# A change to a kernel

A Trainium2 kernel in raw Bass. Each change is traced through the code before it is run; then its result is given, and at the end why.

## The inputs

From the reference program:

~~~python
D_MODEL = 1024
BATCH = 1
SEQ = 2048
DEPTH = 1
DEC_BATCH = 8
DEC_SEQ = 8
PAST_LEN = 8192
PAGE_SIZE = 128
N_HEADS_A = 4
DK = 64
DV = 2 * DK
ROT = DK // 4
ROPE_THETA = 500000.0
A_WIDTH = N_HEADS_A * DV
QK_WIDTH = N_HEADS_A * 2 * DK
B_WIDTH = D_MODEL - A_WIDTH
N_GROUPS_B = 4
C_B = B_WIDTH // N_GROUPS_B
CHUNK = 128
IN_WIDTH = 2 * QK_WIDTH + A_WIDTH + 2 * B_WIDTH
N_EXPERT_GROUPS = 4
EXPERTS_PER_GROUP = 8
N_EXPERTS = N_EXPERT_GROUPS * EXPERTS_PER_GROUP
TOP_K = 2
D_EXPERT = 512
EXPERT_BLOCK = 128
Q_BLOCK = 128
EPS = 1e-6
NEG = -1e30
kernel_name = "hymba_diffattn_chunkgmlp_hmoe_step"
_drawn_inputs = setup_inputs
def setup_inputs(seed: int = 0) -> dict:
    key = jax.random.key(seed)
    ks = jax.random.split(key, 32)
    n_pages = PAST_LEN // PAGE_SIZE
    n_used = DEC_BATCH * n_pages
    n_pool = n_used + n_used // 4
    f32 = jnp.float32
    def nrm(k, shape, s):
        return jax.random.normal(k, shape, f32) * s
    def gain(k, shape):
        return 1.0 + 0.1 * jax.random.normal(k, shape, f32)
    page_table = jax.random.permutation(ks[4], n_pool)[:n_used].reshape(DEC_BATCH, n_pages).astype(jnp.int32)
    return {
        "x_prompt": nrm(ks[0], (BATCH, SEQ, D_MODEL), 1.0),
        "x_sample": nrm(ks[1], (DEC_BATCH, DEC_SEQ, D_MODEL), 1.0),
        "cache_k": nrm(ks[2], (DEPTH, n_pool, PAGE_SIZE, N_HEADS_A, 2, DK), 1.0),
        "cache_v": nrm(ks[3], (DEPTH, n_pool, PAGE_SIZE, N_HEADS_A, DV), 1.0),
        "page_table": page_table,
        "c_prompt": nrm(ks[5], (BATCH, D_MODEL), 1.0),
        "c_sample": nrm(ks[6], (DEC_BATCH, D_MODEL), 1.0),
        "w_ada": nrm(ks[7], (DEPTH, D_MODEL, 6 * D_MODEL), D_MODEL ** -0.5),
        "b_ada": nrm(ks[8], (DEPTH, 6 * D_MODEL), 0.02),
        "g_norm1": gain(ks[9], (DEPTH, D_MODEL)),
        "w_in": nrm(ks[10], (DEPTH, D_MODEL, IN_WIDTH), D_MODEL ** -0.5),
        "lam_p": nrm(ks[11], (DEPTH, 4, DK), 0.1),
        "g_attn": gain(ks[12], (DEPTH, N_HEADS_A, DV)),
        "g_v": gain(ks[13], (DEPTH, B_WIDTH)),
        "w_s": nrm(ks[14], (DEPTH, N_GROUPS_B, CHUNK, CHUNK), CHUNK ** -0.5),
        "b_s": gain(ks[15], (DEPTH, N_GROUPS_B, CHUNK)),
        "g_mlp": gain(ks[16], (DEPTH, B_WIDTH)),
        "w_out": nrm(ks[17], (DEPTH, D_MODEL, D_MODEL), D_MODEL ** -0.5),
        "g_norm2": gain(ks[18], (DEPTH, D_MODEL)),
        "w_router_g": nrm(ks[19], (DEPTH, D_MODEL, N_EXPERT_GROUPS), D_MODEL ** -0.5),
        "b_router_g": nrm(ks[20], (DEPTH, N_EXPERT_GROUPS), 0.01),
        "w_router_e": nrm(ks[21], (DEPTH, D_MODEL, N_EXPERTS), D_MODEL ** -0.5),
        "b_router_e": nrm(ks[22], (DEPTH, N_EXPERTS), 0.01),
        "w_exp_gate": nrm(ks[23], (DEPTH, N_EXPERTS, D_MODEL, D_EXPERT), D_MODEL ** -0.5),
        "w_exp_up": nrm(ks[24], (DEPTH, N_EXPERTS, D_MODEL, D_EXPERT), D_MODEL ** -0.5),
        "w_exp_down": nrm(ks[25], (DEPTH, N_EXPERTS, D_EXPERT, D_MODEL), D_EXPERT ** -0.5),
        "g_final": gain(ks[26], (D_MODEL,)),
    }
def setup_inputs(seed=0):
    import zlib
    import numpy as np
    out = dict(_drawn_inputs(seed))
    spreads = {}
    factors = {'b_router_g': 3.659, 'b_router_e': 4.988}
    for name, (base, spread) in spreads.items():
        noise = np.random.default_rng([zlib.crc32(name.encode()), seed]).standard_normal(out[name].shape)
        drawn = base * np.exp(spread * noise) if base else spread * noise
        out[name] = __import__('jax').numpy.asarray(drawn.astype(out[name].dtype))
    for name, factor in factors.items():
        out[name] = (out[name] * factor).astype(out[name].dtype)
    return out
~~~

## The kernel

This version passes the check below. Parts that the changes do not touch are left out, as marked.

~~~python
import math
from contextlib import ExitStack
import numpy as np
import concourse.bass as bass
from concourse import mybir
F32 = mybir.dt.float32
I32 = mybir.dt.int32
ALU = mybir.AluOpType
ACT = mybir.ActivationFunctionType
AX = mybir.AxisListType
ds = bass.ds
P = 128
D = 1024
KD = D // P
SEQ = 2048
NT = SEQ // P
DB, DQ = 8, 8
ST = DB * DQ
# ... lines 19 to 34 left out
NTOK = SEQ + ST
UNIT = 64
NU = (2 * NTOK + NE * (UNIT - 1)) // UNIT
# ... lines 38 to 43 stand in the diff
W_IN_ORDER = (4, 3, 0, 1, 2)
SURE_BLOCKS = -(-2 * NTOK // P // 2) * 2
MOD_SHIFT1, MOD_GAIN1, MOD_GATE1, MOD_SHIFT2, MOD_GAIN2, MOD_GATE2 = range(6)
def waited(eng, sem, value):
    if not isinstance(value, int) or value > 0:
        eng.wait_ge(sem, value)
def stage_semaphore(nc, used, name):
    used.append(nc.alloc_semaphore(name=name))
    return used[-1]
class Chain:
    def __init__(self, eng, sem, base=0):
        self.eng, self.sem, self.base, self.n = eng, sem, base, 0
    def step(self, ins):
        ins.then_inc(self.sem, 1)
        self.n += 1
    def wait(self):
        self.eng.wait_ge(self.sem, self.base + self.n)
# ... lines 61 to 63 left out
def modulation_inputs(nc, ctx, mem):
    def sb(name, shape):
        return ctx.enter_context(nc.sbuf_tensor(name, shape, F32))
    def sem(name):
# ... lines 68 to 79 stand in the diff
        "b_in": [sem(f"b_ada_in{r}") for r in range(ADA_RING)],
    }
def load_ada_chunk(sp, io, m, c):
    cols = slice(c * 512, (c + 1) * 512)
    r = c % ADA_RING
    sp.dma_start(m["w_ring"][r], io["w_ada"][0].rearrange("(k p) n -> p k n", p=P)[:, :, cols]).then_inc(m["w_in"][r], 16)
    sp.dma_start(m["b_rows"][0:32, r, :], io["b_ada"][:, cols].broadcast_to([32, 512])).then_inc(m["b_in"][r], 16)
def load_w_in(sp, io, mem, c):
    cols = slice(c * 512, (c + 1) * 512)
    sp.dma_start(mem["w_in"][:, :, cols], io["w_in"][0].rearrange("(k p) n -> p k n", p=P)[:, :, cols])\
        .then_inc(mem["w_in_loaded"][c], 16)
def modulation(nc, io, mod_dram, mem, m, small):
    with ExitStack() as ctx:
        def sb(name, shape, dt=F32):
            return ctx.enter_context(nc.sbuf_tensor(name, shape, dt))
        def sem(name):
# ... lines 96 to 107 stand in the diff
        ps_m = ctx.enter_context(nc.psum_tensor("mod_ps_m", [P, 2, 512], F32))
        ps_s = ctx.enter_context(nc.psum_tensor("mod_ps_s", [P, 2, 512], F32))
# ... lines 110 to 118 left out
        with nc.Block() as block:
            @block.sync
            def _(sp):
                sp.dma_start(c_rows[0:1, :], io["c_prompt"]).then_inc(c_in, 16)
                sp.dma_start(c_rows[1:NC9, :], io["c_sample"]).then_inc(c_in, 16)
# ... lines 124 to 131 stand in the diff
                    load_ada_chunk(sp, io, m, c)
                load_w_in(sp, io, mem, W_IN_ORDER[0])
            @block.tensor
            def _(pe):
                pe.wait_ge(silu_done, 1)
                for k in range(KD):
                    last = pe.transpose(ps_t[:, k, 0:NC9], c_silu[:, k * P:(k + 1) * P], ident[0:NC9, 0:NC9])
                last.then_inc(ct_done, 1)
                pe.wait_ge(ct_ready, 1)
                for c in range(CH + 1):
                    if c < CH:
# ... lines 143 to 145 left out
                        for k in range(KD):
                            g = 32 * (k % 4)
                            last = pe.matmul(ps_m[g:g + 32, c % 2, :], c_T[:, k, :], w_ring[c % ADA_RING][:, k, :],
                                             start=(k < 4), stop=(k >= KD - 4), skip_group_check=True)
                        last.then_inc(row_done, 1)
                    if c >= 1:
# ... lines 152 to 155 left out
                        pe.matmul(ps_s[0:ROWS, b, :], sel[:], m_row[:, b, :], start=True, stop=True).then_inc(spread_done, 1)
            @block.scalar
            def _(act):
# ... lines 159 to 161 left out
                for c in range(CH):
                    act.wait_ge(spread_ready, c + 1)
                    part, half = c // 2, c % 2
                    act.dma_start(mod_dram[part, :, half * 512:(half + 1) * 512], spread[:, c % 4, :]).then_inc(stored[c % 4], 16)
                for r in range(4):
                    act.wait_ge(stored[r], 16 * (CH // 4))
            @block.vector
            def _(dve):
                nc.vector.memset(c_T[:], 0.0).then_inc(zeroed, 1)
# ... lines 171 to 174 left out
                nc.vector.tensor_copy(c_T[:, :, 0:NC9], ps_t[:, :, 0:NC9]).then_inc(ct_ready, 1)
                for c in range(CH + 1):
                    if c < CH:
# ... lines 178 to 182 left out
                                                ALU.add).then_inc(row_ready, 1)
                    if c >= 1:
# ... lines 185 to 194 stand in the diff
                            nc.vector.tensor_copy(spread[:, j % 4, :], ps_s[0:ROWS, j % 2, :]).then_inc(spread_ready, 1)
def prompt_mod(dram, part):
    return dram["mod"][part, 0:1, :].broadcast_to([P, D])
def sample_mod(dram, part):
    return dram["mod"][part, 1:1 + ST, :]
def front(nc, io, out, dram, mem):
    with ExitStack() as ctx:
        def sb(name, shape, dt=F32):
            return ctx.enter_context(nc.sbuf_tensor(name, shape, dt))
        def sem(name):
            return stage_semaphore(nc, used, name)
        ident, used = mem["ident"], mem["used_semaphores"]
        w = mem["w_in"]
        kT, V = mem["kT"], mem["V"]
# ... lines 209 to 215 left out
        hT = sb("hT", [P, KD, P])
# ... lines 217 to 231 left out
        tr = ctx.enter_context(nc.psum_tensor("tr", [P, 8, P], F32))
        mix = ctx.enter_context(nc.psum_tensor("mix", [P, GB, P], F32))
        ZQ, ZK, ZV, ZU, ZG = range(5)
# ... lines 235 to 262 left out
        kT_ready = sem("kT_ready")
        obT_ready = sem("obT_ready")
        k_out = sem("k_out")
        v_out = sem("v_out")
        cv_out = sem("cv_out")
# ... lines 268 to 277 stand in the diff
            @block.sync
            def _(sp):
                sp.dma_start(gain[0:ST, :], sample_mod(dram, MOD_GAIN1)).then_inc(par_in, 16)
                sp.dma_start(shift[0:ST, :], sample_mod(dram, MOD_SHIFT1)).then_inc(par_in, 16)
                sp.dma_start(g_v[:], io["g_v"].broadcast_to([P, BW])).then_inc(par_in, 16)
                sp.dma_start(g_mlp[:], io["g_mlp"].broadcast_to([P, BW])).then_inc(par_in, 16)
# ... lines 284 to 290 stand in the diff
                        if p is None:
                            sp.dma_start(gain[:], prompt_mod(dram, MOD_GAIN1)).then_inc(par_p_in, 16)
                            sp.dma_start(shift[:], prompt_mod(dram, MOD_SHIFT1)).then_inc(par_p_in, 16)
                        sp.sem_inc(held_sp, 1)
                        sp.dma_start(x[:], io["x_prompt"][0, ds(nxt * P, P), :]).then_inc(x_in, 16)
                each_tile(sp, step)
            @block.gpsimd
            def _(pool):
                def step(n, p, R, last):
                    if p is not None:
                        pool.wait_ge(qk_ready, n + 1)
                        pool.sem_inc(held_pool, 1)
                        pool.dma_start(out["k_prompt"][ds(p * P, P), :], qk[:, QKW:2 * QKW]).then_inc(k_out, 16)
                        pool.wait_ge(v_ready, n + 1)
                        pool.sem_inc(held_pool, 1)
                        pool.dma_start(out["v_prompt"][ds(p * P, P), :], V[:, ds(p, 1), :]).then_inc(v_out, 16)
                        pool.wait_ge(qT_ready, n + 1)
                        pool.sem_inc(held_pool, 1)
                        pool.dma_start(dram["qT"][ds(p, 1)], qT[:]).then_inc(q_out, 16)
                        pool.wait_ge(obT_ready, n + 1)
                        pool.sem_inc(held_pool, 1)
                        pool.dma_start(dram["obT"][ds(p, 1)], obT[:]).then_inc(ob_out, 16)
                        pool.wait_ge(k_out, (n + 1) * 16)
                        pool.wait_ge(v_out, (n + 1) * 16)
                        pool.wait_ge(q_out, n * 16)
                        pool.wait_ge(ob_out, n * 16)
                    else:
                        pool.wait_ge(vn_ready, 1)
                        pool.dma_start(out["cv_sample"], vn[0:ST, :]).then_inc(cv_out, 16)
                        pool.wait_ge(qk_ready, 1)
                        pool.dma_start(out["k_sample"], qk[0:ST, QKW:2 * QKW]).then_inc(k_out, 16)
                        pool.wait_ge(v_ready, 1)
                        pool.dma_start(out["v_sample"], V_new[:]).then_inc(v_out, 16)
                        pool.wait_ge(cv_out, 16)
                        pool.wait_ge(k_out, 16)
                        pool.wait_ge(v_out, 16)
                each_tile(pool, step)
            @block.tensor
            def _(pe):
                def transpose_h(n, R):
                    pe.wait_ge(h_ready, n + 1)
                    for k in range(KD):
                        last = pe.transpose(z[:, ZQ + k // 4, (k % 4) * P:(k % 4) * P + R], h[0:R, k * P:(k + 1) * P],
                                            ident[0:R, 0:R])
# ... lines 335 to 340 stand in the diff
                            waited(pe, gv_ready, n)
                        if c == ZU:
                            waited(pe, u_ready, n)
                        if c == ZV:
                            waited(pe, v_ready, n)
                        if who == 0:
                            pe.wait_ge(mem["w_in_loaded"][c], 16)
                        for k in range(KD):
# ... lines 349 to 354 stand in the diff
                            for g in range(GB):
                                last = pe.matmul(mix[0:R, g, :], wsT[who][0:R, g, 0:R], vn[0:R, g * P:(g + 1) * P],
                                                 start=True, stop=True)
                            last.then_inc(mix_done, 1)
                    if not last_tile:
                        pe.wait_ge(qk_ready, n + 1)
# ... lines 361 to 366 stand in the diff
                    pe.wait_ge(ob_ready, n + 1)
                    for b in range(GB):
                        last = pe.transpose(mix[:, b, 0:R], ob[0:R, b * P:(b + 1) * P], ident[0:R, 0:R])
                    last.then_inc(obT_done, 1)
# ... lines 371 to 373 left out
            def _(act):
# ... lines 375 to 378 left out
                def hT_copy(n, R):
                    act.wait_ge(hT_done, n + 1)
                    nc.scalar.activation(hT[:, :, 0:R],
                                         z[:, ZQ:ZQ + 2, :].rearrange("p a (b r) -> p (a b) r", r=P)[:, :, 0:R],
                                         ACT.Copy).then_inc(hT_ready, 1)
                def step(n, p, R, last):
                    act.wait_ge(z_done[ZG], n + 1)
                    nc.scalar.activation(gv[0:R, :], z[0:R, ZG, :], ACT.Gelu_apprx_tanh).then_inc(gv_ready, 1)
                    act.wait_ge(z_done[ZU], n + 1)
                    waited(act, ob_ready, n)
                    nc.scalar.activation(u[0:R, :], z[0:R, ZU, :], ACT.Gelu_apprx_tanh).then_inc(u_ready, 1)
                    root(gv_ss, gv_std, n, R, 0, GB, P)
                    act.wait_ge(z_done[ZK], n + 1)
                    waited(act, qkT_done, n)
                    waited(act, k_out, 16 * n)
                    nc.scalar.activation(qk[0:R, :], z[0:R, ZQ:ZQ + 2, :].rearrange("p a b -> p (a b)"),
                                         ACT.Copy).then_inc(qk_copied, 1)
                    if not last:
                        root(x_ss, x_std, n + 1, P, 4, 1, D)
                    act.wait_ge(z_done[ZV], n + 1)
                    act.sem_inc(held_act, 1)
                    dst = V_new[:] if p is None else V[:, ds(p, 1), :]
                    nc.scalar.activation(dst, z[0:R, ZV, :], ACT.Copy).then_inc(v_ready, 1)
                    root(ob_ss, ob_std, n, R, 16, GB, P)
                    if not last:
                        hT_copy(n + 1, P)
                    act.wait_ge(qkT_done, n + 1)
                    waited(act, q_out, 16 * (n - 1))
                    nc.scalar.activation((qT_new if p is None else qT)[:, :, 0:R], tr[:, 0:4, 0:R],
                                         ACT.Copy).then_inc(qT_ready, 1)
                    dst = kT_new[:] if p is None else kT[:, :, ds(p * P, P)]
                    nc.scalar.activation(dst, tr[:, 4:8, 0:R], ACT.Copy).then_inc(kT_ready, 1)
                    act.wait_ge(obT_done, n + 1)
# ... lines 412 to 420 stand in the diff
                v = nc.vector
                def norm_x(n, R, chain):
                    dve.wait_ge(x_in, 16 * (n + 1))
                    if isinstance(n, int) and n == 1:
# ... lines 425 to 432 left out
                def group_norm(src, dst, gains, R, s, ss, std, done, n, chain):
# ... lines 434 to 440 left out
                    v.tensor_tensor(dst[0:R, :], sq[0:R, :], gains[0:R, :], ALU.mult).then_inc(done, 1)
                def step(n, p, R, last):
                    who = int(p is not None)
                    chain = Chain(dve, own, n * LINKS + 2)
# ... lines 445 to 450 stand in the diff
                    tab = rope_at(n, R)
                    chain.step(v.tensor_tensor(r1[0:R], zz[:, :, 0:hr].unsqueeze(2).to_broadcast([R, 16, 2, hr]),
                                               tab(0), ALU.mult))
                    chain.link(v.tensor_tensor(r2[0:R], zz[:, :, hr:ROT].unsqueeze(2).to_broadcast([R, 16, 2, hr]),
                                               tab(1), ALU.mult))
# ... lines 456 to 461 stand in the diff
                    dve.wait_ge(mix_done, n + 1)
                    dve.wait_ge(u_ready, n + 1)
                    waited(dve, obT_done, n)
                    for g in range(GB):
                        chain.step(v.scalar_tensor_tensor(out=u[0:R, g * P:(g + 1) * P], in0=mix[0:R, g, :],
                                                          scalar=bs[who][0:R, g:g + 1], in1=u[0:R, g * P:(g + 1) * P],
                                                          op0=ALU.add, op1=ALU.mult))
# ... lines 469 to 478 stand in the diff
def constants():
    f = np.float32
    inv = (f(500000.0) ** (-np.arange(0, ROT, 2, dtype=f) / f(ROT))).astype(f)
    pos = np.zeros((NT + 1, P), f)
    pos[0, :ST] = PAST + np.arange(ST) % DQ
    pos[1:] = np.arange(SEQ).reshape(NT, P)
# ... lines 485 to 489 left out
    sel = np.zeros((P, 1 + ST), f)
    for j in range(4):
        sel[32 * j, 0] = 1
        sel[32 * j + 1 + s // DQ, 1 + s] = 1
# ... lines 494 to 506 left out
    return {
# ... lines 508 to 511 left out
        "c_sel": sel,
# ... lines 513 to 520 left out
        "c_tok": (np.arange(P)[:, None] + np.array([SEQ] + [P * i for i in range(NT)])[None, :]).astype(f),
# ... lines 522 to 538 left out
def attention_order():
    steps, heads = DB * STEPS, NT * H
# ... lines 541 to 588 left out
def attention(nc, io, dram, mem):
    with ExitStack() as ctx:
        def sb(name, shape, dt=F32):
            return ctx.enter_context(nc.sbuf_tensor(name, shape, dt))
        def sem(name):
            return stage_semaphore(nc, mem["used_semaphores"], name)
# ... lines 595 to 597 left out
        NG = NT // 4
# ... lines 599 to 601 left out
        ident = mem["ident"]
        kT, V = mem["kT"], mem["V"]
# ... lines 604 to 691 left out
        def wait_turned(eng, *what):
            m = turn_at[what]
            eng.wait_ge(bank_turned[m % BANKS], m // BANKS + 1)
        def wait_bank_free(eng, *what):
            m = turn_at[what]
            waited(eng, bank_kept[m % BANKS], m // BANKS)
        def wait_kept(eng, *what):
            m = turn_at[what]
            eng.wait_ge(bank_kept[m % BANKS], m // BANKS + 1)
# ... lines 701 to 708 left out
        head_of = [g for g in range(NT * H) for _ in range(chunks(g))]
        def pages(eng, cache, layout, ring, n, u, arrived):
            for j in range(PS):
                page = eng.value_load(table[0:1, ds(n * PS + j, 1)], min_val=0, max_val=cache.shape[1] - 1)
                eng.dma_start(ring[:, u, j, :], cache[0, ds(page, 1)].rearrange(layout)).then_inc(arrived[u], 16)
        with nc.Block() as block:
            @block.sync
            def _(sp):
# ... lines 717 to 726 left out
                def load_q(i):
                    waited(sp, c_done, chunk_at(4 * (i - 1)) if i >= 2 else 0)
                    sp.dma_start(q[:, i % 2], dram["qT"][i]).then_inc(q_in[i % 2], 16)
                def store_o(i):
                    sp.wait_ge(po_kept, 4 * (i + 1))
                    sp.dma_start(dram["o"][i], o[:, i % 2, :]).then_inc(o_out[i % 2], 16)
# ... lines 733 to 736 left out
                for what, *where in order:
                    if what == "load_k":
                        load_k(*where)
                    elif what == "load_q":
                        load_q(*where)
                    elif what == "store_o":
# ... lines 743 to 745 left out
                for u in range(2):
                    sp.wait_ge(o_out[u], 16 * (NT // 2))
# ... lines 748 to 756 left out
            def _(pe):
                pe.wait_ge(q_made, 2)
                for b in range(DB):
                    for h in range(H):
                        last = pe.matmul(ps_s[32 * h:32 * h + 32, b * ST:(b + 1) * ST], q_all[:, b, h, :], kT_new[:, h, :],
                                         start=True, stop=True, skip_group_check=True)
                last.then_inc(new_done, 1)
                pe.wait_ge(e_new, DB)
                for b in range(DB):
                    last = pe.transpose(ps_pT_new[0:ST, b, :], probs_new[:, b, :], ident[:])
                last.then_inc(pT_new_done, 1)
                pe.wait_ge(pT_new_kept, 1)
                for b in range(DB):
                    for h in range(H):
                        last = pe.matmul(ps_o_new[32 * h:32 * h + 32, b, :], pT_new[:, b, 32 * h:32 * h + 32],
                                         V_new[:, h * DV:(h + 1) * DV], start=True, stop=True, skip_group_check=True)
                last.then_inc(pv_new, 1)
                pe.wait_ge(o_new_kept, 1)
                def turn_k(n, h):
# ... lines 776 to 778 left out
                    for j in range(PS):
                        last = pe.transpose(turned("turn_k", n, h)[:, j * P:(j + 1) * P],
                                            k_ring[:, n % K_RING, j, h * P:(h + 1) * P], ident[:])
# ... lines 782 to 1038 left out
def project(nc, io, dram, mem):
    with ExitStack() as ctx:
        def sb(name, shape, dt=F32):
            return ctx.enter_context(nc.sbuf_tensor(name, shape, dt))
        def sem(name):
            return ctx.enter_context(nc.semaphore(name))
        NR = NEG_G + NE
        T = NT + 1
        ident, eps = mem["ident"], mem["eps"]
# ... lines 1048 to 1102 left out
        with nc.Block() as block:
            @block.sync
            def _(sp):
                def load(k):
                    u = k % 2
                    if k:
                        if k >= 3:
                            sp.wait_ge(o_used, k - 2)
                        sp.dma_start(o[:, u, :], dram["o"][k - 1]).then_inc(o_in[u], 16)
                        if k >= 3:
                            sp.wait_ge(w_done, k - 1)
                        sp.dma_start(obT[:, u], dram["obT"][k - 1]).then_inc(ob_in[u], 16)
# ... lines 1115 to 1118 left out
                sp.dma_start(g_attn[:], io["g_attn"].rearrange("o h e -> o (h e)").broadcast_to([P, AW])).then_inc(gains_in, 16)
                for half in range(2):
                    cols = slice(half * 512, (half + 1) * 512)
                    sp.dma_start(w_out[:, :, cols], io["w_out"][0].rearrange("(k p) n -> p k n", p=P)[:, :, cols])\
                        .then_inc(w_out_in[half], 16)
                load(0)
                for dst, part in ((gate1, MOD_GATE1), (gain2, MOD_GAIN2), (shift2, MOD_SHIFT2)):
                    sp.dma_start(dst[0:ST, 0, :], sample_mod(dram, part)).then_inc(mods_in, 16)
                    sp.dma_start(dst[:, 1, :], prompt_mod(dram, part)).then_inc(mods_in, 16)
                load(1)
                sp.dma_start(b_r[:, 0:NEG_G], io["b_router_g"].broadcast_to([P, NEG_G])).then_inc(router_in, 16)
                sp.dma_start(b_r[:, NEG_G:], io["b_router_e"].broadcast_to([P, NE])).then_inc(router_in, 16)
# ... lines 1131 to 1136 left out
            def _(pool):
                nc.gpsimd.memset(zeros[:], 0.0).then_inc(zeroed, 1)
                pool.wait_ge(zeroed, 1)
                for k in range(T):
# ... lines 1141 to 1147 left out
                    pool.dma_start(dram["x2"][at, :], x2[0:R, u, :]).then_inc(x2_out[u], 16)
                    pool.wait_ge(h2_ready, k + 1)
                    pool.dma_start(dram["h2"][at, :], h2[0:R, u, :]).then_inc(h2_out[u], 16)
# ... lines 1151 to 1155 left out
            def _(pe):
# ... lines 1157 to 1163 left out
                def mix(k, half):
                    u, R = k % 2, rows(k)
                    if k == 0:
                        pe.wait_ge(w_out_in[half], 16)
# ... lines 1168 to 1292 left out
def routing(nc, io, mem, r):
    with ExitStack() as ctx:
        def sb(name, shape, dt=F32):
            return ctx.enter_context(nc.sbuf_tensor(name, shape, dt))
        def sem(name):
            return ctx.enter_context(nc.semaphore(name))
# ... lines 1299 to 1302 left out
        before = sb("before", [P, P])
# ... lines 1304 to 1329 left out
        late = sb("rt_late", [P, 2, T])
# ... lines 1331 to 1336 left out
        half = sb("rt_half", [P, 1])
# ... lines 1338 to 1497 left out
def experts(nc, io, dram, mem, r):
    with ExitStack() as ctx:
        def sb(name, shape, dt=F32):
            return ctx.enter_context(nc.sbuf_tensor(name, shape, dt))
        def sem(name):
            return ctx.enter_context(nc.semaphore(name))
        ident = mem["ident"]
# ... lines 1505 to 1547 left out
        with nc.Block() as block:
            @block.sync
            def _(sp):
# ... lines 1551 to 1571 left out
                def store_y(b, u):
                    sp.wait_ge(y_kept, b + 1)
                    sp.sem_inc(held_sp, 1)
                    sp.dma_start(dram["y"][ds(b * P, P), :], y[:, u, :]).then_inc(y_out[u], 16)
                def step(b, u, i):
                    load_g(b)
                    load_u(b)
                    if not isinstance(b, int) or b >= 3:
                        store_y(b - 3, 1 - u)
                    if not isinstance(b, int) or b >= 1:
                        load_d(b - 1)
# ... lines 1583 to 1602 left out
            def _(pe):
# ... lines 1604 to 1608 left out
                def wide(n, w):
                    for k in range(KD):
                        for s in range(2):
                            rows = slice(UNIT * s, UNIT * (s + 1))
                            last = pe.matmul(ps_gu[rows, n, :], xT[:, k, rows], w[:, s, k, :],
                                             start=(k == 0), stop=(k == KD - 1), skip_group_check=True)
# ... lines 1615 to 1623 left out
                def turn_h(b):
                    pe.wait_ge(hh_ready, b + 1)
                    for k in range(KF):
                        last = pe.transpose(ps_h[:, k, :], hh[:, k * P:(k + 1) * P], ident[:])
                    last.then_inc(hT_done, 1)
                def down(b, u, i):
# ... lines 1630 to 1633 left out
                    for half in range(2):
                        for k in range(KF):
                            for s in range(2):
                                rows = slice(UNIT * s, UNIT * (s + 1))
                                last = pe.matmul(ps_y[rows, half, :], hT[:, k, rows], wd[:, s, k, half * 512:(half + 1) * 512],
                                                 start=(k == 0), stop=(k == KF - 1), skip_group_check=True)
                    last.then_inc(y_done, 1)
                def step(b, u, i):
                    gate_up(b, u, i)
                    turn_x(b + 1, 1 - u, i + u)
                    if not (isinstance(b, int) and b == 0):
                        down(b - 1, 1 - u, i + u - 1)
                    turn_h(b)
# ... lines 1647 to 1649 left out
            def _(act):
# ... lines 1651 to 1661 left out
                def step(b, u, i):
                    silu(b)
                    keep_x(b + 1)
                    if not (isinstance(b, int) and b == 0):
                        keep_y(b - 1, 1 - u, i + u - 1)
# ... lines 1667 to 1670 left out
                def step(b, u, i):
                    waited(dve, hT_done, b)
                    dve.wait_ge(up_done, b + 1)
                    dve.wait_ge(sg_ready, b + 1)
                    nc.vector.tensor_tensor(hh[:], ps_gu[:, 1, :], sg[:], ALU.mult).then_inc(hh_ready, 1)
                    dve.wait_ge(hT_done, b + 1)
                    nc.vector.tensor_copy(hT[:], ps_h[:]).then_inc(hT_kept, 1)
                each_block(dve, step, lambda pairs: None)
def combine(nc, io, out, dram, mem, r):
    with ExitStack() as ctx:
        def sb(name, shape, dt=F32):
            return ctx.enter_context(nc.sbuf_tensor(name, shape, dt))
        def sem(name):
            return ctx.enter_context(nc.semaphore(name))
# ... lines 1685 to 1695 left out
        held_sp, held_pool, held_act, held_dve = (sem(f"c_held_{e}") for e in ("sp", "pool", "act", "dve"))
# ... lines 1697 to 1706 left out
        def each_tile(eng, step):
            for n in range(RING):
                step(n, n, 0)
            with eng.Fori(1, NT // RING - 1) as i:
                for u in range(RING):
                    step(RING * i + u, u, i)
            for n in range(NT - RING, NT + 1):
                step(n, n % RING, n // RING)
        def is_sample(n):
            return isinstance(n, int) and n == NT
        with nc.Block() as block:
            @block.sync
            def _(sp):
                sp.dma_start(gate2[:, 0, :], prompt_mod(dram, MOD_GATE2)).then_inc(par_in, 16)
                sp.dma_start(gate2[0:ST, 1, :], sample_mod(dram, MOD_GATE2)).then_inc(par_in, 16)
                sp.dma_start(g_final[:], io["g_final"].rearrange("(o d) -> o d", o=1).broadcast_to([P, D])).then_inc(par_in, 16)
                def load(n, u, i):
                    waited(sp, out_ready, n - RING + 1)
                    sp.sem_inc(held_sp, 1)
                    if is_sample(n):
                        sp.dma_start(x[0:ST, u, :], dram["x2"][SEQ:NTOK, :]).then_inc(x_in[u], 16)
                    else:
                        sp.dma_start(x[:, u, :], dram["x2"][ds(n * P, P), :]).then_inc(x_in[u], 16)
                each_tile(sp, load)
            @block.gpsimd
            def _(pool):
                def gather(n, u, i):
# ... lines 1734 to 1736 left out
                    for k, dst in ((0, ya), (1, yb)):
# ... lines 1738 to 1741 left out
                        pool.indirect_dma_start(dst[:, u, :], None, dram["y"][:, :],
# ... lines 1743 to 1745 left out
            def _(act):
# ... lines 1747 to 1766 left out
                def step(n, u, i):
                    if not is_sample(n):
                        scale(n + 1, (u + 1) % RING, i + (u == RING - 1))
                    root(n, u)
                    if not (isinstance(n, int) and n == 0):
                        store(n - 1, (u - 1) % RING)
                scale(0, 0, 0)
                each_tile(act, step)
                store(NT, 0)
                for u in range(RING):
                    act.wait_ge(stored[u], 16 * (NT // RING + (u == 0)))
            @block.vector
            def _(dve):
# ... lines 1780 to 1798 left out
                def step(n, u, i):
                    c = Chain(dve, own, (LINKS + 1) * n - (0 if isinstance(n, int) and n == 0 else 1))
                    mix(n, u, i, c)
                    if not (isinstance(n, int) and n == 0):
                        finish(n - 1, (u - 1) % RING, i - (u == 0), c)
                dve.wait_ge(par_in, 48)
                each_tile(dve, step)
                finish(NT, 0, NT // RING, Chain(dve, own, (LINKS + 1) * (NT + 1) - 1))
def small_inputs(nc, ctx, mem):
    def sb(name, shape):
        return ctx.enter_context(nc.sbuf_tensor(name, shape, F32))
# ... lines 1810 to 1817 left out
def load_small(nc, eng, io, mem, w):
    def load(dst, src):
        eng.dma_start(dst, src).then_inc(w["in"], 16)
# ... lines 1821 to 1828 left out
    load(w["lam_rows"][:], io["lam_p"].broadcast_to([P, 4, DK]))
    load(mem["rope"][:], io["c_rope"])
def setup(nc, mem, w):
    with ExitStack() as ctx:
        def sb(name, shape, dt=F32):
            return ctx.enter_context(nc.sbuf_tensor(name, shape, dt))
        def sem(name):
            return stage_semaphore(nc, mem["used_semaphores"], name)
        ident = mem["ident"]
# ... lines 1838 to 1851 left out
        with nc.Block() as block:
# ... lines 1853 to 1878 left out
            def _(pe):
                pe.wait_ge(masked, 1 + GB)
                for g in range(GB):
                    pe.transpose(pt[:, g, :], ws[:, g, :], ident[:])
                    last = pe.transpose(pts[0:ST, g * ST:(g + 1) * ST], ws_s[:, g, :], ident[0:ST, 0:ST])
                last.then_inc(turned, 1)
def program(nc, io, out):
    def scratch(name, shape):
        return nc.dram_tensor(name, shape, F32).ap()
    dram = {
        "mod": scratch("scratch_mod", [6, 1 + ST, D]),
        "qT": scratch("scratch_qT", [NT, P, H, P]),
        "o": scratch("scratch_o", [NT, P, AW]),
        "obT": scratch("scratch_obT", [NT, P, GB, P]),
# ... lines 1893 to 1896 left out
    with ExitStack() as ctx:
        def sb(name, shape, dt=F32, ctx=ctx):
            return ctx.enter_context(nc.sbuf_tensor(name, shape, dt))
        ident = sb("ident", [P, P])
        mem = {
            "ident": ident,
            "eps": sb("eps", [P, 1]),
            "lam": sb("lam", [P, 1]),
            "lg": sb("router_logits", [P, NT + 1, NEG_G + NE]),
            "w_in_loaded": [ctx.enter_context(nc.semaphore(f"w_in_loaded{c}")) for c in range(INW // 512)],
# ... lines 1907 to 1910 left out
        with ExitStack() as attn:
            mem["kT"] = sb("kT", [P, H, SEQ], ctx=attn)
            mem["V"] = sb("V", [P, NT, AW], ctx=attn)
# ... lines 1914 to 1916 left out
            with ExitStack() as proj:
                mem["w_in"] = sb("w_in_sb", [P, KD, INW], ctx=proj)
                mem["rope"] = sb("rope", [P, NT + 1, 2, 2, ROT // 2], ctx=proj)
                mem["wsT_p"] = sb("wsT_p", [P, GB, P], ctx=proj)
# ... lines 1921 to 1926 stand in the diff
                    modulation(nc, io, dram["mod"], mem, m, small)
                    setup(nc, mem, small)
                front(nc, io, out, dram, mem)
            attention(nc, io, dram, mem)
        nc.clear_and_free_semaphores(mem["used_semaphores"])
        nc.all_engine_barrier()
        project(nc, io, dram, mem)
        routed = {
            "gate": sb("gate_weights", [P, 2, NT + 1]),
            "dest": sb("dest_rows", [P, 2, NT + 1], I32),
# ... lines 1937 to 1942 left out
        experts(nc, io, dram, mem, routed)
        combine(nc, io, out, dram, mem, routed)
_INS = ["x_prompt", "x_sample", "cache_k", "cache_v", "page_table", "c_prompt", "c_sample", "w_ada", "b_ada", "g_norm1",
        "w_in", "lam_p", "g_attn", "g_v", "w_s", "b_s", "g_mlp", "w_out", "g_norm2", "w_router_g", "b_router_g",
        "w_router_e", "b_router_e", "w_exp_gate", "w_exp_up", "w_exp_down", "g_final"]
_OUTS = {
    "y_prompt": ((SEQ, D), (1, SEQ, D)),
    "y_sample": ((ST, D), (DB, DQ, D)),
    "k_prompt": ((SEQ, QKW), (1, 1, SEQ, H, 2, DK)),
    "v_prompt": ((SEQ, AW), (1, 1, SEQ, H, DV)),
# ... lines 1953 to 1964 left out
    io, out = {}, {}
    for name, a in arrays.items():
        io[name] = nc.dram_tensor(name, a.shape, _mybir.dt.from_np(a.dtype), kind="ExternalInput").ap()
# ... lines 1968 to 1972 left out
~~~

## The check

Each version is built for the chip and then run in the instruction-level simulator with its race detector on. The run must end, and the outputs must be finite and agree with the reference within bounds. A version can fail by a data race, a semaphore race, a deadlock, NaN or inf, wrong values, a read of memory that it has not written, or a refusal by the build. The simulator fills memory that was never written with NaN and refuses most reads of bytes that still belong to an earlier tile.

## Change 1, to the kernel above

~~~diff
--- before.py
+++ after.py
@@ -38,6 +38,8 @@
 NPAIR = -(-NU // 4)
 NB = 2 * NPAIR
 ADA_RING = 4
+ADA_FIRST = 4
+ADA_LATE = 12 - ADA_FIRST
 PS = 4
 STEPS = NPG // PS
 K_RING, V_RING = 2, 3
@@ -68,12 +70,11 @@
         return stage_semaphore(nc, mem["used_semaphores"], name)
     return {
         "c_rows": sb("c_rows", [1 + DB, D]),
-        "sel": sb("sel", [P, 1 + ST]),
         "w_ring": [x.rearrange("p (k n) -> p k n", k=KD)
                    for place in (mem["kT"][:].rearrange("p h t -> p (h t)"), mem["V"][:].rearrange("p t e -> p (t e)"))
                    for x in (place[:, 0:KD * 512], place[:, KD * 512:])],
         "b_rows": sb("b_ada_rows", [P, ADA_RING, 512]),
-        "gains": sb("mod_gains", [1 + ST, 2, D]),
+        "gains": sb("mod_gains", [1 + ST, D]),
         "c_in": sem("c_in"),
         "g_in": sem("mod_g_in"),
         "w_in": [sem(f"w_ada_in{r}") for r in range(ADA_RING)],
@@ -96,12 +97,11 @@
             return stage_semaphore(nc, mem["used_semaphores"], name)
         NC9 = 1 + DB
         ROWS = 1 + ST
-        CH = 6 * D // 512
-        ident, sel = mem["ident"], m["sel"]
+        CH = ADA_FIRST
+        ident, sel, c_T = mem["ident"], mem["sel"], mem["c_T"]
         c_rows, w_ring, b_rows, gains = m["c_rows"], m["w_ring"], m["b_rows"], m["gains"]
         c_in, g_in, w_in, b_in = m["c_in"], m["g_in"], m["w_in"], m["b_in"]
         c_silu = sb("c_silu", [NC9, D])
-        c_T = sb("c_T", [P, KD, 32])
         m_row = sb("mod_row", [P, 2, 512])
         spread = sb("mod_spread", [ROWS, 4, 512])
         ps_t = ctx.enter_context(nc.psum_tensor("mod_ps_t", [P, KD, 16], F32))
@@ -124,8 +124,7 @@
                 sp.dma_start(ident[:], io["c_ident"]).then_inc(c_in, 16)
                 sp.dma_start(sel[:], io["c_sel"]).then_inc(c_in, 16)
                 load_ada_chunk(sp, io, m, 0)
-                sp.dma_start(gains[:, 0, :], io["g_norm1"].broadcast_to([ROWS, D])).then_inc(g_in, 16)
-                sp.dma_start(gains[:, 1, :], io["g_norm2"].broadcast_to([ROWS, D])).then_inc(g_in, 16)
+                sp.dma_start(gains[:], io["g_norm1"].broadcast_to([ROWS, D])).then_inc(g_in, 16)
                 for c in range(1, CH):
                     waited(sp, row_done, c - ADA_RING + 1)
                     waited(sp, row_ready, c - ADA_RING + 1)
@@ -185,10 +184,10 @@
                         j = c - 1
                         part, half = j // 2, j % 2
                         dve.wait_ge(spread_done, j + 1)
-                        dve.wait_ge(g_in, 32)
+                        dve.wait_ge(g_in, 16)
                         waited(dve, stored[j % 4], 16 * (j // 4))
-                        if part in (MOD_GAIN1, MOD_GAIN2):
-                            g = gains[:, part // 3, half * 512:(half + 1) * 512]
+                        if part == MOD_GAIN1:
+                            g = gains[:, half * 512:(half + 1) * 512]
                             nc.vector.scalar_tensor_tensor(out=spread[:, j % 4, :], in0=ps_s[0:ROWS, j % 2, :], scalar=1.0,
                                                            in1=g, op0=ALU.add, op1=ALU.mult).then_inc(spread_ready, 1)
                         else:
@@ -268,10 +267,31 @@
         q_out = sem("q_out")
         ob_out = sem("ob_out")
         own = sem("front_dve_own")
+        ROWS = 1 + ST
+        UPPER = SEQ // 2
+        w_late = V[:, NT // 2:, :]
+        b_late = kT[:, 0, UPPER:UPPER + 512]
+        late_row = kT[:, 0, UPPER + 512:]
+        late_out = kT[0:ROWS, 1, UPPER:].rearrange("p (a n) -> p a n", a=2)
+        g_late = kT[0:ROWS, 2, UPPER:]
+        ps_row = tr[:, 0:4, :].rearrange("p b t -> p (b t)")
+        ps_spread = tr[0:ROWS, 4:8, :].rearrange("p b t -> p (b t)")
+        late_w_in = sem("late_w_in")
+        late_b_in = sem("late_b_in")
+        late_g_in = sem("late_g_in")
+        late_zeroed = sem("late_zeroed")
+        late_row_done = sem("late_row_done")
+        late_row_ready = sem("late_row_ready")
+        late_spread_done = sem("late_spread_done")
+        late_spread_ready = sem("late_spread_ready")
+        late_stored = [sem("late_stored0"), sem("late_stored1")]
+        def late(p):
+            return p if isinstance(p, int) and p < ADA_LATE else None
         def each_tile(eng, step):
             step(0, None, ST, False)
-            step(1, 0, P, False)
-            with eng.Fori(1, NT - 1) as p:
+            for p in range(ADA_LATE):
+                step(p + 1, p, P, False)
+            with eng.Fori(ADA_LATE, NT - 1) as p:
                 step(p + 1, p, P, False)
             step(NT, NT - 1, P, True)
         with nc.Block() as block:
@@ -284,7 +304,19 @@
                 sp.dma_start(x[0:ST, :], io["x_sample"].rearrange("b q d -> (b q) d")).then_inc(x_in, 16)
                 for c in W_IN_ORDER[1:]:
                     load_w_in(sp, io, mem, c)
+                sp.dma_start(g_late, io["g_norm2"].broadcast_to([ROWS, D])).then_inc(late_g_in, 16)
+                sp.wait_ge(late_zeroed, 2)
+                def load_late(j):
+                    cols = slice((ADA_FIRST + j) * 512, (ADA_FIRST + j + 1) * 512)
+                    waited(sp, late_row_done, j)
+                    sp.dma_start(w_late, io["w_ada"][0].rearrange("(k p) n -> p k n", p=P)[:, :, cols]).then_inc(late_w_in, 16)
+                    waited(sp, late_row_ready, j)
+                    sp.dma_start(b_late[0:32], io["b_ada"][:, cols].broadcast_to([32, 512])).then_inc(late_b_in, 16)
                 def step(n, p, R, last):
+                    if p is None:
+                        load_late(0)
+                    elif late(p) is not None and p + 1 < ADA_LATE:
+                        load_late(p + 1)
                     if not last:
                         sp.wait_ge(h_ready, n + 1)
                         nxt = 0 if p is None else p + 1
@@ -335,6 +367,7 @@
                     last.then_inc(hT_done, 1)
                 def step(n, p, R, last_tile):
                     who = int(p is not None)
+                    j = late(p)
                     pe.wait_ge(hT_ready, n + 1)
                     for c in (ZG, ZU, ZQ, ZK, ZV):
                         if c == ZG:
@@ -349,6 +382,17 @@
                             last = pe.matmul(z[0:R, c, :], hT[:, k, 0:R], w[:, k, c * 512:(c + 1) * 512],
                                              start=(k == 0), stop=(k == KD - 1))
                         last.then_inc(z_done[c], 1)
+                        if c == ZG and j is not None:
+                            pe.wait_ge(late_w_in, 16 * (j + 1))
+                            pe.wait_ge(kT_ready, n)
+                            for k in range(KD):
+                                g = 32 * (k % 4)
+                                last = pe.matmul(ps_row[g:g + 32, :], mem["c_T"][:, k, :], w_late[:, k, :],
+                                                 start=(k < 4), stop=(k >= KD - 4), skip_group_check=True)
+                            last.then_inc(late_row_done, 1)
+                        if c == ZQ and j is not None:
+                            pe.wait_ge(late_row_ready, j + 1)
+                            pe.matmul(ps_spread, mem["sel"][:], late_row, start=True, stop=True).then_inc(late_spread_done, 1)
                         if c == ZK:
                             pe.wait_ge(vn_ready, n + 1)
                             waited(pe, obT_ready, n)
@@ -361,6 +405,8 @@
                         transpose_h(n + 1, P)
                     pe.wait_ge(qk_ready, n + 1)
                     waited(pe, kT_ready, n)
+                    if j is not None:
+                        pe.wait_ge(late_spread_ready, j + 1)
                     for b in range(8):
                         last = pe.transpose(tr[:, b, 0:R], qk[0:R, b * P:(b + 1) * P], ident[0:R, 0:R])
                     last.then_inc(qkT_done, 1)
@@ -412,9 +458,16 @@
                     waited(act, ob_out, 16 * (n - 1))
                     nc.scalar.activation((obT_new if p is None else obT)[:, :, 0:R], mix[:, :, 0:R],
                                          ACT.Copy).then_inc(obT_ready, 1)
+                    if late(p) is not None:
+                        part, half = (ADA_FIRST + p) // 2, p % 2
+                        act.wait_ge(late_spread_ready, p + 1)
+                        act.dma_start(dram["mod"][part, :, half * 512:(half + 1) * 512], late_out[:, p % 2, :])\
+                            .then_inc(late_stored[p % 2], 16)
                 root(x_ss, x_std, 0, ST, 4, 1, D)
                 hT_copy(0, ST)
                 each_tile(act, step)
+                for place in range(2):
+                    act.wait_ge(late_stored[place], 16 * (ADA_LATE // 2))
             LINKS = 14
             @block.vector
             def _(dve):
@@ -445,6 +498,8 @@
                     waited(dve, cv_out, 16 if not isinstance(n, int) or n else 0)
                     dve.wait_ge(gv_ready, n + 1)
                     group_norm(gv, vn, g_v, R, 0, gv_ss, gv_std, vn_ready, n, chain)
+                    if late(p) is not None:
+                        add_late_bias(p)
                     dve.wait_ge(qk_copied, n + 1)
                     zz = qk[0:R, :].rearrange("p (m d) -> p m d", d=DK)
                     hr = ROT // 2
@@ -456,6 +511,8 @@
                     v.tensor_tensor(qk[0:R, :].rearrange("p (m d) -> p m d", d=DK)[:, :, 0:ROT],
                                     r1[0:R].rearrange("p m t j -> p m (t j)"), r2[0:R].rearrange("p m t j -> p m (t j)"),
                                     ALU.add).then_inc(qk_ready, 1)
+                    if late(p) is not None:
+                        keep_late(p)
                     if not last:
                         dve.wait_ge(hT_done, n + 1)
                         norm_x(n + 1, P, chain)
@@ -469,10 +526,29 @@
                     chain.wait()
                     group_norm(u, ob, g_mlp, R, 16, ob_ss, ob_std, ob_ready, n, chain)
                     assert chain.n == (LINKS if not last else LINKS - 2), chain.n
+                def add_late_bias(j):
+                    dve.wait_ge(late_row_done, j + 1)
+                    dve.wait_ge(late_b_in, 16 * (j + 1))
+                    waited(dve, late_spread_done, j)
+                    v.tensor_tensor(late_row, ps_row, b_late, ALU.add).then_inc(late_row_ready, 1)
+                def keep_late(j):
+                    part, half = (ADA_FIRST + j) // 2, j % 2
+                    dve.wait_ge(late_spread_done, j + 1)
+                    waited(dve, late_stored[j % 2], 16 * (j // 2))
+                    if part == MOD_GAIN2:
+                        dve.wait_ge(late_g_in, 16)
+                        v.scalar_tensor_tensor(out=late_out[:, j % 2, :], in0=ps_spread, scalar=1.0,
+                                               in1=g_late[:, half * 512:(half + 1) * 512], op0=ALU.add, op1=ALU.mult)\
+                            .then_inc(late_spread_ready, 1)
+                    else:
+                        v.tensor_copy(late_out[:, j % 2, :], ps_spread).then_inc(late_spread_ready, 1)
                 def rope_at(n, R):
                     t = mem["rope"]
                     src = t[0:R, ds(n, 1)].rearrange("p o a t j -> p (o a) t j")
                     return lambda a: src[:, a].unsqueeze(1).to_broadcast([R, 16, 2, ROT // 2])
+                v.memset(b_late[32:P // 2], 0.0).then_inc(late_zeroed, 1)
+                v.memset(b_late[P // 2:P], 0.0).then_inc(late_zeroed, 1)
+                dve.wait_ge(late_zeroed, 2)
                 dve.wait_ge(par_in, 64)
                 norm_x(0, ST, Chain(dve, own, 0))
                 each_tile(dve, step)
@@ -1921,6 +1997,8 @@
                 mem["wsT_s"] = sb("wsT_s", [ST, GB, ST], ctx=proj)
                 mem["bs_p"] = sb("bs_p", [P, GB], ctx=proj)
                 mem["bs_s"] = sb("bs_s", [ST, GB], ctx=proj)
+                mem["sel"] = sb("sel", [P, 1 + ST], ctx=proj)
+                mem["c_T"] = sb("c_T", [P, KD, 32], ctx=proj)
                 with ExitStack() as first:
                     m = modulation_inputs(nc, first, mem)
                     small = small_inputs(nc, first, mem)
~~~

### Trace

1. The hunks in order.
 - Constants: `ADA_FIRST = 4`, `ADA_LATE = 8`.
 - `modulation_inputs`: `sel` leaves, `gains` becomes `[65, D]`.
 - `modulation`: `CH` goes from 12 to 4; `sel` and `c_T` come from `mem`; `g_in` expects 16.
 - `front`: `w_late` lies on V tiles 8..15. `b_late`, `late_row`, `late_out` and `g_late` lie on kT columns 1024..2047 of heads 0, 0, 1 and 2. `ps_row` and `ps_spread` are the halves of `tr`. Ten semaphores are new, and eight prompt tiles are unrolled.
 - SP: `load_late`. PE: late matmuls after ZG, a spread after ZQ, a wait before the transposes. ACT: late stores and end waits. DVE: `add_late_bias`, `keep_late`, two memsets.
 - `program`: `sel` and `c_T` live in `proj`.

2. `modulation` with four chunks. Chunks 0..3 are parts 0 and 1. Each `stored[r]` gets one store, and the end wait is `16 * (CH // 4)` = 16. The one gains DMA matches `wait_ge(g_in, 16)`. `front` reads only SHIFT1 and GAIN1 at its start, and these are stored. `c_T` is written by the DVE there and stays allocated through `front`. This part holds.

3. Shapes and bytes. V is `[P, 16, 512]`, so `V[:, 8:, :]` is `[P, 8, 512]`, which matches `(k p) n -> p k n` with 8 k. `late_out` is `[65, 2, 512]`: place 0 is kT head 1, columns 1024..1535; place 1 is columns 1536..2047. `tr` is 8·128·4 = 4096 bytes, so `ps_row` and `ps_spread` take one 2 KiB bank each. The new resident space is 1024 + 260 bytes per partition, small; the total cannot be formed from the printed lines.

4. Operand rules. The memsets start at partitions 32 (32 rows) and 64 (64 rows). `tensor_tensor(late_row, ps_row, b_late)` has one PSUM input. The spread matmul has N = 512 and M = 65, one bank. The first four late matmuls use `start=True`, each in its own quadrant. The Trainium skill's PSUM page says that such a start clears the bank only on the quadrants written, so k = 4..7 accumulate correctly. No refusal shows.

5. Is the bias added once? Rows 0..31 of `b_late` come from the DMA. Rows 32..127 are zeroed, and the DVE waits `late_zeroed` 2 before its reads. `sel` sums the four quadrants. Chunk 4+j maps to part `(4+j)//2`, giving parts 2..5. GAIN2 is j = 4, 5 and takes `g_late` half 0, 1. The values are right.

6. Can `w_late` be overwritten while read? Load j waits `late_row_done >= j`, so load 1 follows the matmuls of j = 0. PE waits `late_w_in >= 16(j+1)`. Load j+1 is issued only after PE passed that wait, so only one DMA is in flight per semaphore. `b_late` has the same shape through `late_row_ready`. Both close.

7. Bank use in `tr`. At n = 1 PE waits `kT_ready >= 1`, which ACT raises after both of its reads of `tr`. The spread waits `late_row_ready`. The transposes wait `late_spread_ready >= j+1`, after the DVE has read the spread bank. For n = 8 (j = 7) the counts are 8, 8, 8. No collision.

8. Is there a cycle? In tile n PE does ZG, late row, ZU, ZQ, then waits `late_row_ready`. The DVE reaches `add_late_bias` after `group_norm` of gv, which needs ACT's gv, u and root. ACT needs z_done of ZG and ZU plus `ob_ready` of the previous tile, all before the PE wait. SP at step p waits `late_row_done >= p+1`, met in the same tile, and only then loads the next x. The DVE wants that x after `keep_late(p)`. `keep_late(j)` waits `late_stored[j % 2] >= 16(j//2)`; for j = 2 that is 16, from the store of tile p = 0, issued earlier. No deadlock.

9. When do real V and kT writes reach the borrowed halves? Tiles p = 0..7 write V tiles 0..7 and kT columns 0..1023, outside the late areas. The first real write above is p = 8, n = 9: V tile 8 and kT columns 1024..1151 of all heads. ACT waits `z_done[ZV] >= 10` before V. PE issued the last reads of `w_late` (n = 8) earlier, and matmuls complete in order, so `w_late` closes. `b_late` is last read by the DVE at n = 8, before the DVE raised `qk_ready` 10, which PE waits before `qkT_done` 10, which ACT waits. `late_row` and `g_late` close through the same waits.

10. And `late_out`? Its reader is a DMA issued by ACT: `act.dma_start(dram["mod"]..., late_out[:, p % 2, :]).then_inc(late_stored[p % 2], 16)`. Place 0 is stored for p = 0, 2, 4, 6, reaching 16, 32, 48, 64. The DVE waits before refills are 16 for j = 2, 32 for j = 4, 48 for j = 6. The completion of p = 6's store is the count 64. The only wait for 64 is `act.wait_ge(late_stored[place], 16 * (ADA_LATE // 2))`, placed after `each_tile`.

11. At p = 8 ACT runs `act.wait_ge(qkT_done, 10)`, `waited(act, q_out, 16 * 8)`, the qT copy, then the activation into `kT[:, :, ds(1024, 128)]`. This overwrites head 1, columns 1024..1151, rows 0..64, which are `late_out[:, 0, 0:128]`, the source of p = 6's store. None of those waits covers `late_stored[0] = 64`. ACT issued the DMA earlier, but issue on its queue does not mean that the read ended. The DMA page of the Trainium skill gives the completion semaphore as the ordering a kernel author has. The two accesses stay unordered.

12. Place 1 repeats this: p = 7's store reads columns 1536..2047, p = 12 first writes there, and count 64 is again awaited only at the end. ACT's left-out lines 375 to 378 are untouched by the change and cannot name the new `late_stored`.

13. Are the DRAM results visible to `project`? The end waits of 64 on both places cover all eight stores before the block ends, so that side is sound.

14. Weighing. Values, counts and progress hold. The fault is the missing order between the last store from each `late_out` place and the real K writes into the same kT bytes. In time the small store probably ends well before, so values would likely be right, but nothing orders the accesses and the race detector is on. The forecast is a data race on kT, met first at p = 8 against the store of p = 6.

Verdict before the run: it fails with a data race (chance of passing: 10 in 100).

### Result

The version failed with a data race.

~~~text
RaceCondition: Single-core race (core 0)
WRITE(kT) without proper synchronization with prior op READ(kT) that updates late_stored0 to 64, but this WRITE only waited on late_stored0 >= 48. The prior op is SDMA packets on HWDGE queue of Activation (qActDynamicHW) engines 0,1,2,3,4,5,6,7,8,9,10,11,12 (#32 on engine 0).
Prior Instruction I-1729 : ACT DMACopy wait:S[late_spread_ready]>=7 out=[dt.float32@scratch_mod_set+332800:[[1024, 65], [1, 512]]] in=[dt.float32@kT_set+3072:[[8192, 65], [1, 512]]] queue=qActDynamicHW mode=Copy oob_is_err=True cce_op=AluOpType.bypass single_packet=False ant_dge_precooked=True  update:S[late_stored0]+=16
Current Instruction I-1809 : ACT Activation out=[dt.float32@kT_set:R[Activation_tmp_1807][[8192, 128], [2048, 4], [1, 128]]] in=[dt.float32@tr_set+512:[[1024, 128], [1, 512]], 0, 1, 0] func=ActivationFunctionType.Copy  update:S[kT_ready]++1
~~~

## Trying a fix

Step 11 found this. Prior I-1729 is p = 6's store: its wait is `late_spread_ready` 7, its update makes `late_stored0` 64. Current I-1809, the kT copy, is covered only to 48, the DVE's j = 6 wait. Step 12's place 1 needs the same.

~~~diff
--- before.py
+++ after.py
@@ -464,9 +464,10 @@
                         act.dma_start(dram["mod"][part, :, half * 512:(half + 1) * 512], late_out[:, p % 2, :])\
                             .then_inc(late_stored[p % 2], 16)
+                        if p + 1 == ADA_LATE:
+                            for place in range(2):
+                                act.wait_ge(late_stored[place], 16 * (ADA_LATE // 2))
                 root(x_ss, x_std, 0, ST, 4, 1, D)
                 hT_copy(0, ST)
                 each_tile(act, step)
-                for place in range(2):
-                    act.wait_ge(late_stored[place], 16 * (ADA_LATE // 2))
             LINKS = 14
             @block.vector
~~~

ACT now waits for 64 on both places at the end of p = 7, before any kT copy of p = 8 or p = 12, so both last stores have finished reading. Four stores of 16 per place make 64, all issued by then, and they need no later step, so no cycle arises. No space is added. The remaining risk is a second fault in the later tiles or stages, which the first run did not reach; the traced orders there look closed. Chance of passing: 88 in 100.

The patched version passed the check.

The pass confirms that waiting for 64 on both places before p = 8 clears the race; the patched version was not run on a chip. This is a cure: both stores have finished before the first real kT write above column 1023. It gives up their overlap with ACT's work at the start of p = 8 and, for place 1, with tiles 8 to 11. Place 1's share was not tested alone.

## Why change 1 failed

A compute engine's write to the source of a DMA is ordered after the DMA's read by a wait, direct or through other semaphores, for the full completion count; issuing both from ACT does not order them. This rests on the Trainium skill's DMA page. Before the change `spread` was a buffer of its own, and ACT waited for all `stored` counts inside `modulation`'s block.

A chip has the same gap: a late store could carry K values into the modulation scratch. No run shown here produced that damage.

The trace in hindsight. The forecast before the run was right, by the true cause. Steps 10 and 11 decided it: they separated the refill waits from the final count and found the first overlapping write.

Step 12's second instance is real in the code, though the message does not name place 1, and the patched version closes it with the wait on both places. Step 12 set the left-out ACT lines aside soundly, and the message confirms that no hidden wait covered place 0. The patched version passes with the borrowed `w_late`, `b_late`, `late_row` and `g_late` unchanged, which fits steps 6 to 9 for the simulator.

To carry over. When staging buffers are borrowed from a tensor that later receives its real data, check the last DMA read from each place: waits that only guard refills stop one store short, so let the first real write by a compute engine follow, directly or through other waits, a wait for the final completion count.
